# A change to a kernel

A Trainium2 kernel in Tile for eight cores. Each change is traced through the code before it is run; then its result is given, and at the end why.

## The inputs

From the reference program:

~~~python
D_MODEL = 2048
BATCH = 1
SEQ = 256
DEPTH = 1
CHUNK = 64
Q_BLOCK = 128
D_CONV = D_MODEL // 2
CONV_GROUPS = 8
CONV_K = 3
QK_NOPE = 128
QK_ROPE = 64
V_HEAD = 128
MLA_HEADS = (D_MODEL // 2) // V_HEAD
D_ATTN_OUT = MLA_HEADS * V_HEAD
Q_LORA = D_MODEL // 4
KV_LORA = D_MODEL // 4
ROPE_THETA = 10000.0
D_MIX = D_CONV + D_ATTN_OUT
IN_SPLIT_SIZES = (D_CONV, D_CONV, D_CONV, Q_LORA, KV_LORA, QK_ROPE)
IN_COLS = sum(IN_SPLIT_SIZES)
PEER_HEADS = 8
PEER_N_KEYS = 128
PEER_N_EXPERTS = PEER_N_KEYS * PEER_N_KEYS
PEER_QDIM = 256
PEER_TOPK = 16
PEER_TOKEN_BLOCK = 128
N_MOD = 6
EPS = 1e-6
NEG_INF = -1e30
kernel_name = 'hybrid_conv_mla_peer_adaln_block'
_drawn_inputs = setup_float32
def setup_float32(seed: int = 0) -> dict:
    key = jax.random.key(0)
    ks = jax.random.split(key, 20)
    f32 = jnp.float32
    nrm = lambda k, shape, s: jax.random.normal(k, shape, f32) * s
    gain = lambda k, shape: 1.0 + 0.02 * jax.random.normal(k, shape, f32)
    L = DEPTH
    return {
        'x': jax.random.normal(ks[0], (BATCH, SEQ, D_MODEL), f32),
        'c': jax.random.normal(ks[1], (BATCH, D_MODEL), f32),
        'w_ada': nrm(ks[2], (L, D_MODEL, N_MOD * D_MODEL), 0.5 * D_MODEL ** -0.5),
        'b_ada': nrm(ks[3], (L, N_MOD * D_MODEL), 0.02),
        'g_norm_mix': gain(ks[4], (L, D_MODEL)),
        'w_in': nrm(ks[5], (L, D_MODEL, IN_COLS), D_MODEL ** -0.5),
        'conv_w': nrm(ks[6], (L, CONV_K, D_CONV), CONV_K ** -0.5),
        'g_q_lat': gain(ks[7], (L, Q_LORA)),
        'w_uq': nrm(ks[8], (L, Q_LORA, MLA_HEADS * (QK_NOPE + QK_ROPE)), Q_LORA ** -0.5),
        'g_kv_lat': gain(ks[9], (L, KV_LORA)),
        'w_ukv': nrm(ks[10], (L, KV_LORA, MLA_HEADS * (QK_NOPE + V_HEAD)), KV_LORA ** -0.5),
        'g_out_conv': gain(ks[11], (L, D_CONV)),
        'g_out_attn': gain(ks[12], (L, D_ATTN_OUT)),
        'w_out': nrm(ks[13], (L, D_MIX, D_MODEL), D_MIX ** -0.5),
        'g_norm_ffn': gain(ks[14], (L, D_MODEL)),
        'peer_w_q': nrm(ks[15], (L, D_MODEL, PEER_HEADS * PEER_QDIM), D_MODEL ** -0.5),
        'peer_sub_keys': nrm(ks[16], (L, PEER_HEADS, 2, PEER_N_KEYS, PEER_QDIM // 2), (PEER_QDIM // 2) ** -0.5),
        'peer_u': nrm(ks[17], (L, PEER_N_EXPERTS, D_MODEL), D_MODEL ** -0.5),
        'peer_v': nrm(ks[18], (L, PEER_N_EXPERTS, D_MODEL), PEER_HEADS ** -0.5),
        'g_final': gain(ks[19], (D_MODEL,)),
    }
def setup_float32(seed=0):
    import zlib
    import numpy as np
    out = dict(_drawn_inputs(seed))
    spreads = {}
    factors = {'g_norm_mix': 6.227,
     'g_q_lat': 8.0,
     'g_kv_lat': 8.0,
     'g_out_conv': 53.746,
     'g_out_attn': 21.419,
     'g_norm_ffn': 24.758,
     'g_final': 24.733}
    for name, (base, spread) in spreads.items():
        noise = np.random.default_rng([zlib.crc32(name.encode()), seed]).standard_normal(out[name].shape)
        drawn = base * np.exp(spread * noise) if base else spread * noise
        out[name] = __import__('jax').numpy.asarray(drawn.astype(out[name].dtype))
    for name, factor in factors.items():
        out[name] = (out[name] * factor).astype(out[name].dtype)
    return out
def setup_inputs():
    return {k: jnp.asarray(v).astype(jnp.bfloat16) for k, v in setup_float32(0).items()}
~~~

## The kernel

This version passes the check below. Parts that the changes do not touch are left out, as marked.

~~~python
import numpy as np
from concourse import mybir
import concourse.bass as bass
BF = mybir.dt.bfloat16
F32 = mybir.dt.float32
U32 = mybir.dt.uint32
AF = mybir.ActivationFunctionType
ALU = mybir.AluOpType
AX = mybir.AxisListType
ALL = ("core_a", "core_b", "hbm")
GRP = [list(range(8))]
EPS = 1e-6
BIG = 1e30
SETA = "natural_log_exp_and_others"
def input_shard_spec():
    return {
# ... lines 17 to 25 left out
        "peer_sub_keys": (None, ALL, None, None, None),
# ... lines 27 to 29 left out
def _tables():
# ... lines 31 to 33 left out
    rope = np.concatenate([cos, cos, -sin, sin], 0).astype(np.float32)
# ... lines 35 to 51 left out
    return rope, sel, tab, sqt
def kernel(tc, ins, outs):
    nc = tc.nc
    V, S, T, G = nc.vector, nc.scalar, nc.tensor, nc.gpsimd
    out = outs[0]
    def exchange(items, kind, split=False):
        with tc.collective(replica_groups=GRP, shared_outs=[o for o, _, _ in items], sems=len(items) if split else 1) as cc:
            if split:
                incs = [cc.remote_dma_broadcast_einops(o, i, remote_sem=r, **{kind: pat}) for r, (o, i, pat) in zip(cc.sems, items)]
                for r, n, (o, _, _) in zip(cc.sems, incs, items):
                    cc.wait_inc(r, n, acquire=[o])
                return
            (r,) = cc.sems
            tot = 0
            for o, i, pat in items:
                tot += cc.remote_dma_broadcast_einops(o, i, remote_sem=r, **{kind: pat})
            cc.wait_inc(r, tot, acquire=[o for o, _, _ in items])
    rope_np, sel_np, tab_np, sqt_np = _tables()
    rope_d = nc.inline_tensor(rope_np, name="ropetab")
    tab_d = nc.inline_tensor(tab_np, name="tabtab")
    sqt_d = nc.inline_tensor(sqt_np, name="sqttab")
    sel_d = nc.inline_tensor(sel_np, name="seltab")
    pid = nc.sync.partition_id()
    from contextlib import ExitStack
    es = ExitStack()
    psT = es.enter_context(tc.psum_pool(name="psT", bufs=2))
    psA = es.enter_context(tc.psum_pool(name="psA", bufs=5))
    psWcm = tc.psum_pool(name="psW", bufs=1)
    psW = psWcm.__enter__()
    WRM = psW.tile([128, 512], F32, name="WRM")
    tpn = [0]
    psX = []
    def tp():
        tpn[0] += 1
        if psX and tpn[0] % 3 == 0:
            return psX[0].tile([128, 1024], BF, name="tpx", tag="tpx")
        return psT.tile([128, 1024], BF, name="tp", tag="tp")
    def pa():
        return psA.tile([128, 512], F32, name="pa", tag="pa")
    P = es.enter_context(tc.sbuf_pool(name="P", bufs=1, side="left"))
    F2cm = tc.sbuf_pool(name="F2", bufs=1, side="left")
    F2 = F2cm.__enter__()
    F1cm = tc.sbuf_pool(name="F1", bufs=1, side="right")
    F1 = F1cm.__enter__()
    es.enter_context(tc.manual_schedule())
    IOTF = P.tile([128, 128], F32, name="IOTF")
# ... lines 98 to 107 stand in the diff
    X = F1.tile([128, 2, 2048], BF, name="X")
# ... lines 109 to 117 stand in the diff
    load_ada(F2, 0, "adm", 3)
    load_ada(F2, 1, "adm", 3)
    winv = ins["w_in"][0].rearrange("(k p) n -> p k n", p=128)
    WL = F1.tile([128, 16, 128], BF, name="WL")
    nc.sync.dma_start(out=WL[:], in_=winv[:, :, bass.ds(3072 + pid * 128, 128)])
    S.preload_act_table_set(SETA)
    IDF = P.tile([128, 128], F32, name="IDF")
    V.memset(IDF[:], 0.0)
    G.affine_select(out=IDF[:], in_=IDF[:], pattern=[[-1, 128]], compare_op=ALU.not_equal, fill=1.0, base=0, channel_multiplier=1)
    RTB = P.tile([12, 128], BF, name="RTB")
    RT2 = P.tile([32, 128], BF, name="RT2")
    V.memset(RT2[:], 0.0)
    bav = ins["b_ada"][0].rearrange("(a x) -> a x", a=6)
    pidG = nc.gpsimd.partition_id()
    for b in range(2):
        G.dma_start(out=RTB[6 * b:6 * b + 6], in_=bav[:, bass.ds(pidG * 256 + b * 128, 128)])
    G.dma_start(out=RT2[0:2], in_=ins["g_norm_ffn"][0].rearrange("(k p) -> k p", p=128))
    G.dma_start(out=RT2[4:8], in_=ins["g_q_lat"][0].rearrange("(k p) -> k p", p=128))
    G.dma_start(out=RT2[8:12], in_=ins["g_kv_lat"][0].rearrange("(k p) -> k p", p=128))
    G.dma_start(out=RT2[2:4], in_=ins["g_final"][:].rearrange("(k p) -> k p", p=128))
    G.dma_start(out=RT2[12:13], in_=ins["g_out_conv"][:, :])
    G.dma_start(out=RT2[13:14], in_=ins["g_out_attn"][:, :])
    G.dma_start(out=RT2[14:17], in_=ins["conv_w"][0])
    IDB = P.tile([128, 128], BF, name="IDB")
    V.tensor_copy(out=IDB[:], in_=IDF[:])
    ONEF = P.tile([128, 128], F32, name="ONEF")
    V.memset(ONEF[:], 1.0)
    ONEB = P.tile([128, 128], BF, name="ONEB")
    V.memset(ONEB[:], 1.0)
    EPST = P.tile([128, 1], F32, name="EPST")
    V.memset(EPST[:], EPS)
    QM = P.tile([1, 128], BF, name="QM")
    V.memset(QM[:, 0:64], 1.0)
    V.memset(QM[:, 64:128], 0.0)
    KM = P.tile([1, 256], BF, name="KM")
    V.memset(KM[:, 0:192], 0.0)
    V.memset(KM[:, 192:256], -BIG)
    pidV = nc.vector.partition_id()
    def rsqrt(dst, src, tmp, n):
        S.activation(out=tmp, in_=src, func=AF.Ln, scale=1.0 / n, bias=EPST[:src.shape[0], 0:1])
        S.activation(out=dst, in_=tmp, func=AF.Exp, scale=-0.5)
    def warm(n):
        for _ in range(n):
            T.matmul(WRM[:], lhsT=IDB[:], rhs=IDB[:, None, :].to_broadcast([128, 4, 128]), start=True, stop=True)
    tp1 = tp()
    T.transpose(tp1[:, 0:32], RT1[:], IDB[0:32, 0:32])
    VT1 = P.tile([128, 32], F32, name="VT1")
    V.tensor_copy(out=VT1[:], in_=tp1[:, 0:32])
    cc_ = P.tile([128, 16], F32, name="cc_")
    CHL = P.tile([128, 16, 2], BF, name="CHL")
    V.tensor_scalar_max(cc_[:], VT1[:, 0:16], -80.0)
    S.activation(out=cc_[:], in_=cc_[:], func=AF.Exp, scale=-1.0)
    V.tensor_scalar_add(cc_[:], cc_[:], 1.0)
    V.reciprocal(out=cc_[:], in_=cc_[:])
    V.tensor_tensor(out=cc_[:], in0=cc_[:], in1=VT1[:, 0:16], op=ALU.mult)
    V.tensor_copy(out=CHL[:, :, 0], in_=cc_[:])
    V.tensor_tensor(out=CHL[:, :, 1], in0=cc_[:], in1=CHL[:, :, 0], op=ALU.subtract)
    MODL = P.tile([128, 6, 2], F32, name="MODL")
    VTB = P.tile([128, 12], F32, name="VTB")
    def gemv_half(a, ps, hf):
        for b in range(2):
            for k in range(8 * hf, 8 * hf + 8):
                T.matmul(ps[b][:, 0:2], lhsT=AD[a][:, k, b * 128:(b + 1) * 128], rhs=CHL[:, k], start=k == 0, stop=k == 15)
    def mod_fin(a, ps):
        for b in range(2):
            V.tensor_reduce(out=MODL[:, a, b:b + 1], in_=ps[b][:, 0:2], axis=AX.X, op=ALU.add)
        V.tensor_tensor(out=MODL[:, a], in0=MODL[:, a], in1=VTB[:].rearrange("p (b a) -> p a b", b=2)[:, a], op=ALU.add)
    def mod_part(a):
        ps = [pa(), pa()]
        gemv_half(a, ps, 0)
        gemv_half(a, ps, 1)
        mod_fin(a, ps)
    warm(9)
    psm0 = [pa(), pa()]
    gemv_half(0, psm0, 0)
    tp2 = tp()
    T.transpose(tp2[:, 0:12], RTB[:], IDB[0:12, 0:12])
    V.tensor_copy(out=VTB[:], in_=tp2[:, 0:12])
    gemv_half(0, psm0, 1)
    mod_fin(0, psm0)
    psm1 = [pa(), pa()]
    gemv_half(1, psm1, 0)
    gemv_half(1, psm1, 1)
# ... lines 201 to 207 stand in the diff
    V.tensor_copy(out=VT2[:], in_=tp3[:, 0:32])
    GLC = P.tile([128, 1], F32, name="GLC")
    V.tensor_copy(out=GLC[:], in_=VT2[:, bass.ds(pidV + 4, 1)])
    nc.sync.dma_start(out=X[:, 0], in_=xv[:, 0])
    nc.sync.dma_start(out=X[:, 1], in_=xv[:, 1])
    WR = F1.tile([128, 16, 64], BF, name="WR")
    nc.sync.dma_start(out=WR[:], in_=winv[:, :, 4096:4160])
    WUQ = F2.tile([128, 4, 256], BF, name="WUQ")
    WUK = F2.tile([128, 4, 256], BF, name="WUK")
    nc.sync.dma_start(out=WUQ[:, :, 0:192], in_=ins["w_uq"][0].rearrange("(r i) n -> i r n", i=128))
    nc.sync.dma_start(out=WUK[:], in_=ins["w_ukv"][0].rearrange("(r i) n -> i r n", i=128))
    XO = F2.tile([128, 2, 256], BF, name="XO")
    nc.sync.dma_start(out=XO[:], in_=xv[:, :, bass.ds(pid * 256, 256)])
    SEL = P.tile([16, 384], F32, name="SEL")
    nc.sync.dma_start(out=SEL[:], in_=sel_d[:, :])
    ROPE = F2.tile([128, 256], F32, name="ROPE")
    nc.sync.dma_start(out=ROPE[:], in_=rope_d[:, :])
    WC = F1.tile([128, 3, 16, 128], BF, name="WC")
    nc.sync.dma_start(out=WC[:, 1], in_=winv[:, :, bass.ds(1024 + pid * 128, 128)])
    nc.sync.dma_start(out=WC[:, 2], in_=winv[:, :, bass.ds(2048 + pid * 128, 128)])
    XT = F1.tile([128, 16, 2, 128], BF, name="XT")
    A1 = P.tile([128, 8, 2], F32, name="A1")
    A1f = A1[:].rearrange("p r b -> p (r b)")
    SHB = P.tile([128, 16, 2], BF, name="SHB")
    ZH = F1.tile([128, 16, 257], BF, name="ZH")
    WH = F1.tile([128, 16, 128], BF, name="WH")
    WLo = F1.tile([128, 16, 128], BF, name="WLo")
    RH2 = F1.tile([128, 16, 128], BF, name="RH2")
    def x_half(u):
        for hf in range(2):
            t = tp()
            for j in range(8):
                k = hf * 8 + j
                T.transpose(t[:, j * 128:(j + 1) * 128], X[:, u, k * 128:(k + 1) * 128], IDB[:])
            (V.tensor_copy if hf or u else S.copy)(out=XT[:, hf * 8:hf * 8 + 8, u], in_=t[:].rearrange("p (j t) -> p j t", j=8))
    warm(5)
    V.tensor_scalar_add(A1[:], MODG[:, :, 2:4], 1.0)
    V.tensor_tensor(out=A1[:], in0=A1[:], in1=VT1[:, 16:32].rearrange("p (r b) -> p r b", b=2), op=ALU.mult)
    shv = MODG[:, :, 0:2]
    shh = SHB[:, :, 0].rearrange("p (r b) -> p r b", b=2)
    w32s = []
    def w_mult(g):
        ks = slice(4 * g, 4 * g + 4)
        w32 = F1.tile([128, 4, 128], F32, name="w32", bufs=2)
        w32s.append(w32)
        V.tensor_tensor(out=w32[:], in0=WL[:, ks], in1=A1f[:, ks, None].to_broadcast([128, 4, 128]), op=ALU.mult)
        S.copy(out=WH[:, ks], in_=w32[:])
    def w_lo(g, eng):
        ks = slice(4 * g, 4 * g + 4)
        eng.tensor_tensor(out=WLo[:, ks], in0=w32s[g][:], in1=WH[:, ks], op=ALU.subtract)
    for g in range(4):
        w_mult(g)
        if g == 1:
            w_lo(0, V)
            w_lo(1, G)
    V.tensor_copy(out=shh, in_=shv)
    w_lo(2, V)
    w_lo(3, G)
    V.tensor_tensor(out=SHB[:, :, 1].rearrange("p (r b) -> p r b", b=2), in0=shv, in1=shh, op=ALU.subtract)
    V.tensor_copy(out=ZH[:, :, 256].rearrange("p (r b) -> p r b", b=2), in_=shv)
    def zh(g, eng):
        ks = slice(4 * g, 4 * g + 4)
        eng.tensor_tensor(out=ZH[:, ks, 0:256], in0=XT[:, ks].rearrange("p k u t -> p k (u t)"), in1=A1f[:, ks, None].to_broadcast([128, 4, 256]), op=ALU.mult)
    x_half(0)
    SQJ = F1.tile([128, 2048], BF, name="SQJ")
    ss1 = P.tile([128, 2], F32, name="ss1")
    lt2 = P.tile([128, 2], F32, name="lt2")
    S.activation(out=SQJ[:], in_=X[:, 0], func=AF.Square, accum_out=ss1[:, 0:1])
    S.activation(out=SQJ[:], in_=X[:, 1], func=AF.Square, accum_out=ss1[:, 1:2])
    rsqrt(ss1[:], ss1[:], lt2[:], 2048.0)
    warm(6)
    r32 = F1.tile([128, 16, 64], F32, name="r32")
    G.tensor_tensor(out=r32[:], in0=WR[:], in1=A1f[:, :, None].to_broadcast([128, 16, 64]), op=ALU.mult)
    def xk(k):
        return XT[:, k].rearrange("p u t -> p (u t)")
    BC = P.tile([128, 8], F32, name="BC")
    pL = pa()
    pB_ = pa()
    for k in range(16):
        T.matmul(pB_[:, 0:2], lhsT=WL[:, k], rhs=SHB[:, k], start=k == 0, stop=k == 15)
    def lat_mm(u, ks=range(16)):
        for k in ks:
            T.matmul(pL[:, u * 128:(u + 1) * 128], lhsT=WH[:, k], rhs=XT[:, k, u], start=k == 0, stop=False)
            T.matmul(pL[:, u * 128:(u + 1) * 128], lhsT=WLo[:, k], rhs=XT[:, k, u], start=False, stop=k == 15)
    DG = F1.tile([128, 2, 128], F32, name="DG")
    RS = F1.tile([128, 256], F32, name="RS")
    pr = pa()
    x_half(1)
    lat_mm(0)
    V.tensor_reduce(out=BC[:, 0:1], in_=pB_[:, 0:2], axis=AX.X, op=ALU.add)
    V.tensor_tensor(out=BC[:, 5:6], in0=BC[:, 0:1], in1=GLC[:], op=ALU.mult)
    zh(2, V)
    zh(0, G)
    for u in range(2):
        V.tensor_scalar_mul(DG[:, u], IDF[:], ss1[:, u:u + 1])
    zh(3, V)
    lat_mm(1, range(12))
    T.matmul(pr[:, 256:512], lhsT=ONEF[:], rhs=DG[:].rearrange("p u t -> p (u t)"), start=True, stop=True)
    lat_mm(1, range(12, 16))
    S.copy(out=RH2[:, :, 0:64], in_=r32[:])
    G.tensor_tensor(out=RH2[:, :, 64:128], in0=r32[:], in1=RH2[:, :, 0:64], op=ALU.subtract)
    G.tensor_copy(out=WUQ[:, :, 192:224], in_=WUQ[:, :, 160:192])
    G.tensor_copy(out=WUQ[:, :, 224:256], in_=WUQ[:, :, 128:160])
    S.copy(out=RS[:], in_=pr[:, 256:512])
    Lr = F1.tile([128, 256], F32, name="Lr")
    Lg = F1.tile([128, 256], F32, name="Lg")
    sqL = F1.tile([128, 256], F32, name="sqL")
    LT = F2.tile([128, 2, 256], BF, name="LT")
    SQ2 = F1.tile([1, 256], F32, name="SQ2")
    V.tensor_tensor(out=Lr[:], in0=pL[:, 0:256], in1=RS[:], op=ALU.mult)
    S.activation(out=LT[:, 0], in_=Lr[:], func=AF.Identity, scale=GLC[:, 0:1], bias=BC[:, 5:6])
    V.tensor_scalar(out=Lg[:], in0=Lr[:], scalar1=BC[:, 0:1], scalar2=GLC[:, 0:1], op0=ALU.add, op1=ALU.mult)
    S.activation(out=sqL[:], in_=Lr[:], func=AF.Square, bias=BC[:, 0:1])
# ... lines 321 to 356 stand in the diff
        eng.tensor_tensor(out=t1[:], in0=ps[0:64, 0:256], in1=ROPE[0:64], op=ALU.mult)
        eng.tensor_tensor(out=t2[:], in0=ps[64:128, 0:256], in1=ROPE[64:128], op=ALU.mult)
        eng.tensor_tensor(out=t1[:], in0=t1[:], in1=t2[:], op=ALU.add)
        return t1
    MC = F2.tile([128, 256], BF, name="MC")
    MA = F2.tile([128, 256], BF, name="MA")
    cgs = F1.tile([128, 256], F32, name="cgs")
    th = F1.tile([128, 256], F32, name="th")
    Z = F1.tile([128, 258], F32, name="Z")
# ... lines 366 to 376 stand in the diff
        T.matmul(pS[:, 258 + u:259 + u], lhsT=SG[:, u * 128:(u + 1) * 128], rhs=SEL[0:8, 0:1], start=True, stop=True)
    T.matmul(pS[:, 0:256], lhsT=SEL[0:8, 128:256], rhs=SG[:], start=True, stop=True)
    pKn, pQr = pa(), pa()
    for r in range(8):
        T.matmul(pKn[:, 0:256], lhsT=WUK[:, r // 2, 0:128], rhs=LG[:, 4 + r // 2, r % 2], start=r == 0, stop=r == 7)
    for r in range(8):
        T.matmul(pQr[:, 0:256], lhsT=WUQ[:, r // 2, 128:256], rhs=LG[:, r // 2, r % 2], start=r == 0, stop=r == 7)
# ... lines 384 to 423 stand in the diff
    mx = F2.tile([128, 2], F32, name="mx")
# ... lines 425 to 434 stand in the diff
        qs = slice(b * 128, b * 128 + 128)
        ps = pss_[b]
        mm = [(QM[:], KM[:, 256 - nk:256]), (QNH[:, qs], KNH[:, 0:nk]), (QNH[:, qs], KNL[:, 0:nk]),
# ... lines 438 to 445 stand in the diff
        V.scalar_tensor_tensor(out=mx[:, b:b + 1], in0=mx[:, b:b + 1], scalar=-1.0, in1=rqs[:, b:b + 1], op0=ALU.mult, op1=ALU.mult)
# ... lines 447 to 453 stand in the diff
        V.reciprocal(out=sm[:, b:b + 1], in_=sm[:, b:b + 1])
# ... lines 455 to 466 stand in the diff
    V.scalar_tensor_tensor(out=yc[:], in0=Z[:, 2:258], scalar=VT2[:, 16:17], in1=yc[:], op0=ALU.mult, op1=ALU.add)
    def gn_sq(src):
        q = F2.tile([128, 256], BF, name="gsq", bufs=2)
        r_ = F2.tile([128, 256], F32, name="gr", bufs=2)
        S.activation(out=q[:], in_=src, func=AF.Square)
        ps = pa()
        T.matmul(ps[:, 0:256], lhsT=ONEB[:], rhs=q[:], start=True, stop=True)
        rsqrt(r_[:], ps[:, 0:256], r_[:], 128.0)
        return r_
    pO = pa()
# ... lines 477 to 501 stand in the diff
    US, UT = {}, {}
    def u_load(i):
        US[i] = UST.tile([128, 2048], BF, name="us", tag="us")
        for c in range(4):
            nc.sync.dma_start(out=US[i][:, c * 512:(c + 1) * 512], in_=ins["peer_u"][0, i * 128:(i + 1) * 128, c * 512:(c + 1) * 512])
    def u_half(i, hf):
        if hf == 0:
            UT[i] = UV.tile([128, 16, 128], BF, name="ut", tag="uv")
        t = tp()
        for k in range(8):
# ... lines 512 to 535 stand in the diff
            T.matmul(pY[b][:, 0:256], lhsT=WO[:, 8 + r, b * 128:(b + 1) * 128], rhs=MGA[:, r], start=r == 0, stop=False)
# ... lines 537 to 542 stand in the diff
        V.tensor_scalar_mul(YI[:, b, 0:256], XNT[:, b], GF[:, b:b + 1])
    pq = pa()
    for b in range(2):
# ... lines 546 to 587 stand in the diff
    V.tensor_copy(out=KT[:], in_=pk[:, 0:256].rearrange("p (s n) -> p s n", s=2))
    PRE = L.tile([128, 16, 256], BF, name="PRE")
    UB = L.tile([128, 16], F32, name="UB")
    def a_half(i, hf):
        if hf == 0:
            AP[i] = pa()
        ps = AP[i]
        for k in range(8 * hf, 8 * hf + 8):
            T.matmul(ps[:, 0:257], lhsT=UT[i][:, k], rhs=yk(k, 257), start=k == 0, stop=k == 15)
        if hf == 1:
            V.tensor_tensor(out=PRE[:, i], in0=ps[:, 0:256], in1=R2[:], op=ALU.mult)
            V.tensor_copy(out=UB[:, i:i + 1], in_=ps[:, 256:257])
    AP = {}
    u_load(3)
    GT = [L.tile([128, 8, 16, 16], BF, name=f"GT{u}") for u in range(2)]
    S2 = L.tile([128, 2, 2, 128], BF, name="S2")
    v16 = L.tile([128, 2, 2, 16], F32, name="v16")
    LSs = L.tile([128, 2, 3, 16], F32, name="LSs")
    b16 = L.tile([128, 2, 16], F32, name="b16")
    zz = L.tile([128, 2], F32, name="zz")
    eb = L.tile([128, 2, 2, 16], F32, name="eb")
    def topk():
        pSc = pa()
        for u in range(2):
            for s in (1, 0):
                o_ = pSc[:, (u * 2 + s) * 128:(u * 2 + s + 1) * 128]
                T.matmul(o_, lhsT=QH[:, s, u * 128:(u + 1) * 128], rhs=KT[:, s], start=True, stop=False)
                T.matmul(o_, lhsT=QL[:, s, u * 128:(u + 1) * 128], rhs=KT[:, s], start=False, stop=True)
        m8 = L.tile([128, 4, 8], F32, name="m8")
        for i in range(4):
            V.max(out=m8[:, i], in_=pSc[:, i * 128:(i + 1) * 128])
        sc = L.tile([128, 2, 2, 128], F32, name="sc")
        scf = sc[:].rearrange("p u s n -> p (u s) n")
        V.tensor_tensor(out=scf, in0=pSc[:].rearrange("p (i n) -> p i n", i=4), in1=m8[:, :, 0:1].to_broadcast([128, 4, 128]), op=ALU.subtract)
        V.tensor_copy(out=S2[:, :, 0], in_=sc[:, :, 1])
        V.tensor_tensor(out=S2[:, :, 1], in0=sc[:, :, 1], in1=S2[:, :, 0], op=ALU.subtract)
        V.tensor_tensor(out=sc[:, :, 1], in0=S2[:, :, 0], in1=S2[:, :, 1], op=ALU.add)
        sd = L.tile([128, 2, 2, 128], F32, name="sd")
        ix = L.tile([128, 2, 16], U32, name="ix")
        cand = L.tile([128, 2, 16, 16], F32, name="cand")
        cd2 = L.tile([128, 2, 16, 16], F32, name="cd2")
# ... lines 629 to 635 left out
        V.tensor_tensor(out=cand[:], in0=v16[:, :, 0, :, None].to_broadcast([128, 2, 16, 16]), in1=v16[:, :, 1, None, :].to_broadcast([128, 2, 16, 16]), op=ALU.add)
# ... lines 637 to 644 left out
        for u in range(2):
            V.tensor_scalar(out=c2s[u], in0=cus[u], scalar1=b16[:, u, 15:16], scalar2=BIG, op0=ALU.is_lt, op1=ALU.mult)
        V.tensor_tensor(out=cd2[:], in0=cd2[:], in1=v16[:, :, 1, None, :].to_broadcast([128, 2, 16, 16]), op=ALU.add)
        V.tensor_reduce(out=LSs[:, :, 2], in_=cd2[:], axis=AX.X, op=ALU.min)
# ... lines 649 to 651 left out
        V.tensor_copy(out=LSs[:, :, 0], in_=ix[:])
    def gates1():
        S.activation(out=eb[:, :, 0], in_=b16[:], func=AF.Exp)
        S.activation(out=eb[:, :, 1], in_=v16[:, :, 0], func=AF.Exp)
        V.tensor_reduce(out=zz[:], in_=eb[:, :, 0], axis=AX.X, op=ALU.add)
        V.reciprocal(out=zz[:], in_=zz[:])
        V.tensor_tensor(out=LSs[:, :, 1], in0=eb[:, :, 1], in1=zz[:, :, None].to_broadcast([128, 2, 16]), op=ALU.mult)
# ... lines 659 to 661 left out
    G.tensor_copy(out=REP[:], in_=SEL[:, 256:384])
    def lists():
        pl = pa()
# ... lines 665 to 667 left out
        V.tensor_copy(out=LS[:].rearrange("p u s j -> p (u s j)"), in_=pl[0:48, 0:256])
        items = [(RH[8 * hl:8 * hl + 8, u], S2[:, u, hl], "R (S j) n -> S R j n") for u in range(2) for hl in range(2)]
        items += [(LD[q][:], LS[16 * q:16 * q + 16], "R a u S j -> S (R a) u j") for q in range(3)]
        exchange(items, "rearrange")
    GSt, Gst = {}, {}
    def g_a(qq):
        u, q = divmod(qq, 4)
        if q == 0:
            GSt[u] = L.tile([128, 8, 16, 16], BF, name="GS", bufs=2)
        j0 = q * 4
        pe2 = pa()
        T.matmul(pe2[:], lhsT=REP[:], rhs=RH[:, u, j0:j0 + 4].rearrange("p j n -> p (j n)"), start=True, stop=True)
        e2 = L.tile([128, 4, 128], BF, name="e2", bufs=2)
        S.activation(out=e2[:], in_=pe2[:].rearrange("p (j n) -> p j n", j=4), func=AF.Exp)
        Rm = L.tile([128, 4, 128], BF, name="Rm", bufs=2)
        P1 = L.tile([128, 4, 128], BF, name="P1", bufs=2)
        for j in range(4):
            V.tensor_scalar(out=P1[:, j], in0=IOT[:], scalar1=LD[0][:, u, j0 + j:j0 + j + 1], scalar2=LD[1][:, u, j0 + j:j0 + j + 1], op0=ALU.is_equal, op1=ALU.mult)
        for j in range(4):
            V.scalar_tensor_tensor(out=Rm[:, j], in0=pe2[:, j * 128:(j + 1) * 128], scalar=LD[2][:, u, j0 + j:j0 + j + 1], in1=e2[:, j], op0=ALU.is_ge, op1=ALU.mult)
        Gst[qq] = (Rm, P1)
    def g_b(qq):
# ... lines 690 to 692 left out
        pgm = pa()
        for j in range(4):
            T.matmul(pgm[:, j * 128:(j + 1) * 128], lhsT=Rm[:, j], rhs=P1[:, j], start=True, stop=True)
        S.copy(out=GSv[:, :, 4 * q:4 * q + 4].rearrange("p i t -> p t i"), in_=pgm[:].rearrange("p (t i) -> p t i", t=4))
        if q == 3:
            exchange([(GT[u][:], GSt[u][:], "R p S a t -> S p R a t")], "rearrange")
    VTl = {}
    def v_load(n):
        q, g = divmod(n, 4)
        VTl[n] = UV.tile([128, 4, 512], BF, name="vt", tag="uv")
        for c in range(4):
            r0 = g * 512 + c * 128
            nc.sync.dma_start(out=VTl[n][:, c], in_=ins["peer_v"][0, r0:r0 + 128, q * 512:(q + 1) * 512])
# ... lines 706 to 709 left out
    def last_prep1():
        XN = L.tile([128, 2, 256], F32, name="XN", tag="qt")
        px = pa()
# ... lines 713 to 715 left out
        S.copy(out=XN[:], in_=px[:].rearrange("p (u d) -> p u d", u=2))
        exchange([(XNF0[:], XN[:], "R (S j) u d -> S (R j) u d")], "rearrange")
    def last_prep1b():
# ... lines 719 to 722 left out
        G.tensor_copy(out=W2[:], in_=TAB[:, 128:264])
    GAl = []
    def last_prep2():
        GC = L.tile([128, 4], F32, name="GC")
        V.tensor_copy(out=GC[:, 0:2], in_=MODL[:, 5])
        V.tensor_copy(out=GC[:, 2:4], in_=VT2[:, 2:4])
        pc_ = pa()
        T.transpose(pc_[0:4, 0:128], GC[:], IDF[:])
        GCT = L.tile([4, 128], F32, name="GCT")
        V.tensor_copy(out=GCT[:], in_=pc_[0:4, 0:128])
        GA = L.tile([32, 128], F32, name="GA")
        GAl.append(GA)
        exchange([(GA[:], GCT[:], "R q p -> S (R q) p")], "repeat")
    def last_prep3():
        GA = GAl[0]
        pg = pa()
        for q in range(4):
            T.matmul(pg[:, q * 128:(q + 1) * 128], lhsT=SQT[:, q * 128:(q + 1) * 128], rhs=GA[:], start=True, stop=True)
        V.tensor_copy(out=GB[:], in_=pg[:])
    hooks = {}
    def at(unit, fn, *a):
        hooks.setdefault(unit, []).append((fn, a))
# ... lines 745 to 753 left out
    at(24, mod_part, 5)
# ... lines 755 to 758 left out
    def gelu(i):
        S.activation(out=PRE[:, i], in_=PRE[:, i], func=AF.Gelu, bias=UB[:, i:i + 1])
    def g_mult(u, i):
        av = PRE[:, i, u * 128:(u + 1) * 128].rearrange("p (r j) -> p r j", r=8)
        V.tensor_tensor(out=av, in0=av, in1=GT[u][:, :, i], op=ALU.mult)
# ... lines 764 to 769 left out
    for i in range(16):
        if i + 1 < 16:
            u_half(i + 1, 0)
        run(2 * i)
        a_half(i, 0)
        if i + 1 < 16:
            u_half(i + 1, 1)
            if i + 4 < 16:
                u_load(i + 4)
        a_half(i, 1)
        run(2 * i + 1)
        if i == 4:
            load_ada(L, 5, "ad5", 1)
# ... lines 783 to 789 left out
    psX.clear()
    psF = [tp()[:].bitcast(F32), tp()[:].bitcast(F32)]
    RPs = {}
    def v_mm(u, q, ps, ks, cols=slice(0, 512)):
        for i in ks:
            T.matmul(ps[:, cols], lhsT=PRE[:, i, u * 128:(u + 1) * 128], rhs=VTl[q * 4 + i // 4][:, i % 4, cols], start=i == 0, stop=i == 15)
    def v_out(u, q, ps, eng):
        PO = L.tile([128, 512], BF, name="PO", bufs=2)
        (S.copy if eng is S else V.tensor_copy)(out=PO[:], in_=ps[:])
        RPs[u, q] = L.tile([128, 512], BF, name="RP", bufs=4)
        exchange([(RPs[u, q][:], PO[:], "R (S j) n -> S (R j) n")], "rearrange")
    def v_chunk(u, q, eng):
        ps = pa()
        v_mm(u, q, ps, range(16))
        v_out(u, q, ps, eng)
    def v_sum(u, q):
        for hf in range(2):
            s = 2 * q + hf
            T.matmul(psF[u][:, 0:256], lhsT=W2[:, 7 - s:135 - s], rhs=RPs[u, q][:, hf * 256:(hf + 1) * 256], start=s == 0, stop=s == 7)
    fst = {}
    def fin_1(u):
        fo = L.tile([128, 256], F32, name="fo", bufs=2)
        fj = L.tile([128, 256], F32, name="fj")
        ss = L.tile([128, 2], F32, name="ss", bufs=2)
        fst[u] = (fo, ss)
        V.tensor_tensor(out=fo[:], in0=psF[u][:, 0:256], in1=GB[:, 0:256], op=ALU.mult)
        V.tensor_tensor(out=fo[:], in0=fo[:], in1=XNF[:, u], op=ALU.add)
        S.activation(out=fj[:], in_=fo[:], func=AF.Square, accum_out=ss[:, 0:1])
        V.tensor_tensor(out=fo[:], in0=fo[:], in1=GB[:, 256:512], op=ALU.mult)
    def fin_2(u):
        fo, ss = fst[u]
        FO = L.tile([128, 256], BF, name="FO", bufs=2)
        ps = pa()
        T.matmul(ps[:, 0:1], lhsT=TAB[:, 0:128], rhs=ss[:, 0:1], start=True, stop=True)
        rsqrt(ss[:, 1:2], ps[:, 0:1], ss[:, 1:2], 1.0)
        V.tensor_scalar_mul(FO[:], fo[:], ss[:, 1:2])
        FG = L.tile([128, 8, 256], BF, name="FG")
        exchange([(FG[:], FO[:], "R p f -> S p R f")], "repeat")
# ... lines 828 to 843 left out
    ps12 = pa()
# ... lines 845 to 854 left out
    es.close()
~~~

## The check

Each version is built for the chip and then run in the instruction-level simulator with its race detector on. The run must end, and the outputs must be finite and agree with the reference within bounds. A version can fail by a data race, a semaphore race, a deadlock, NaN or inf, wrong values, a read of memory that it has not written, or a refusal by the build. The simulator fills memory that was never written with NaN and refuses most reads of bytes that still belong to an earlier tile. Tile gives a tile its slot at its first write; tiles of one tag take their slots in the order in which the code first writes them, while other ready work may be reordered; a deadlock over slots is found when the kernel is built.

## Change 1, to the kernel above

~~~diff
--- before.py
+++ after.py
@@ -98,10 +98,11 @@
     IOT = P.tile([128, 128], BF, name="IOT")
     GD = P.tile([1, 64], BF, name="GD")
     gate_n = [0]
-    def gate(ap):
+    GDF = P.tile([1, 64], F32, name="GDF")
+    def gate(ap, f32=False):
         n = gate_n[0]
         gate_n[0] += 1
-        nc.sync.dma_start(out=GD[0:1, n:n + 1], in_=ap)
+        nc.sync.dma_start(out=(GDF if f32 else GD)[0:1, n:n + 1], in_=ap)
     RT1 = P.tile([32, 128], BF, name="RT1")
     S.dma_start(out=RT1[0:16], in_=ins["c"][0].rearrange("(k p) -> k p", p=128))
     S.dma_start(out=RT1[16:32], in_=ins["g_norm_mix"][0].rearrange("(k p) -> k p", p=128))
@@ -109,9 +110,10 @@
     xv = ins["x"][0].rearrange("(u p) d -> p u d", p=128)
     adav = ins["w_ada"][0].rearrange("(k p) n -> p k n", p=128)
     AD = {}
-    def load_ada(pool, a, tag, bufs=2):
-        AD[a] = pool.tile([128, 16, 256], BF, name=f"ad{a}", tag=tag, bufs=bufs)
-        for hf in range(2):
+    def load_ada(pool, a, tag, bufs=2, hfs=(0, 1)):
+        if a not in AD:
+            AD[a] = pool.tile([128, 16, 256], BF, name=f"ad{a}", tag=tag, bufs=bufs)
+        for hf in hfs:
             nc.sync.dma_start(
                 out=AD[a][:, 8 * hf:8 * hf + 8],
                 in_=adav[:, 8 * hf:8 * hf + 8, bass.ds(a * 2048 + pid * 256, 256)])
@@ -201,7 +203,7 @@
     mod_fin(1, psm1)
     MODG = P.tile([128, 8, 4], F32, name="MODG")
     exchange([(MODG[:], MODL[:, 0:2].rearrange("p a b -> p (a b)"), "R p f -> S p R f")], "repeat")
-    gate(MODL[0:1, 1, 0:1].bitcast(BF)[:, 0:1])
+    gate(MODL[0:1, 1, 0:1], True)
     tp3 = tp()
     T.transpose(tp3[:, 0:32], RT2[:], IDB[0:32, 0:32])
     VT2 = P.tile([128, 32], F32, name="VT2")
@@ -321,36 +323,38 @@
     V.tensor_tensor(out=LT[:, 1], in0=Lg[:], in1=LT[:, 0], op=ALU.subtract)
     for k in range(4, 8):
         S.activation(out=ZH[:, k, 0:256], in_=xk(k), func=AF.Identity, scale=A1f[:, k:k + 1])
-    warm(5)
-    pss = pa()
-    T.matmul(pss[0:1, 0:256], lhsT=ONEF[:, 0:1], rhs=sqL[:], start=True, stop=True)
-    V.tensor_copy(out=SQ2[:], in_=pss[0:1, 0:256])
-    def conv_mm(j, p_):
-        for k in range(16):
+    def conv_mm(j, p_, ks=range(16)):
+        for k in ks:
             T.matmul(p_[:, 0:257], lhsT=WC[:, j, k], rhs=ZH[:, k, 0:257], start=k == 0, stop=k == 15)
     pR = pa()
     pRb = pa()
     for k in range(16):
         T.matmul(pRb[0:64, 0:2], lhsT=WR[:, k], rhs=SHB[:, k], start=k == 0, stop=k == 15)
-    for k in range(16):
-        T.matmul(pR[:, 0:256], lhsT=RH2[:, k], rhs=xk(k), start=k == 0, stop=k == 15)
+    for k in range(8):
+        T.matmul(pR[:, 0:256], lhsT=RH2[:, k], rhs=xk(k), start=k == 0, stop=False)
+    pss = pa()
+    T.matmul(pss[0:1, 0:256], lhsT=ONEF[:, 0:1], rhs=sqL[:], start=True, stop=True)
+    V.tensor_copy(out=SQ2[:], in_=pss[0:1, 0:256])
+    for k in range(8, 16):
+        T.matmul(pR[:, 0:256], lhsT=RH2[:, k], rhs=xk(k), start=False, stop=k == 15)
+    pC = pa()
+    conv_mm(1, pC)
     LG = F2.tile([128, 8, 2, 256], BF, name="LG")
     SG = F2.tile([8, 256], F32, name="SG")
     exchange([(LG[:], LT[:], "R p a t -> S p R a t"), (SG[:], SQ2[:], "R p t -> S (R p) t")], "repeat")
-    gate(SQ2[0:1, 0:1].bitcast(BF)[:, 0:1])
+    gate(SQ2[0:1, 0:1], True)
     nc.sync.dma_start(out=WC[:, 0], in_=winv[:, :, bass.ds(pid * 128, 128)])
-    load_ada(F2, 2, "adm", 3)
-    load_ada(F2, 4, "adm", 3)
     WO = F2.tile([128, 16, 256], BF, name="WO")
     wov = ins["w_out"][0].rearrange("(k p) n -> p k n", p=128)
     nc.sync.dma_start(out=WO[:, 8:16], in_=wov[:, 8:16])
+    nc.sync.dma_start(out=WO[:, 0:8], in_=wov[:, 0:8])
+    load_ada(F2, 2, "adm", 3)
+    load_ada(F2, 4, "adm", 3, (0,))
     WQ = P.tile([128, 16, 256], BF, name="WQ")
     wqv = ins["peer_w_q"][0].rearrange("(k p) n -> p k n", p=128)
     def wq_load(*cs):
         for c in cs:
             nc.sync.dma_start(out=WQ[:, 4 * c:4 * c + 4], in_=wqv[:, 4 * c:4 * c + 4])
-    nc.sync.dma_start(out=WO[:, 0:8], in_=wov[:, 0:8])
-    wq_load(0, 1)
     def rope(ps, eng=V):
         t1 = F2.tile([64, 256], F32, name="rp1", bufs=2)
         t2 = F2.tile([64, 256], F32, name="rp2", bufs=2)
@@ -366,11 +370,23 @@
     yc = F1.tile([128, 256], F32, name="yc")
     krs = F1.tile([128, 256], F32, name="krs")
     krl_ = F1.tile([64, 256], F32, name="krl_")
+    KA = F2.tile([128, 256], BF, name="KA")
+    KB = F2.tile([128, 256], BF, name="KB")
+    G.memset(Z[:, 0:2], 0.0)
     V.tensor_reduce(out=BC[0:64, 4:5], in_=pRb[0:64, 0:2], axis=AX.X, op=ALU.add)
     S.copy(out=krl_[:], in_=pR[64:128, 0:256])
     V.tensor_tensor(out=krs[0:64], in0=pR[0:64, 0:256], in1=krl_[:], op=ALU.add)
     V.tensor_tensor(out=krs[0:64], in0=krs[0:64], in1=RS[0:64], op=ALU.mult)
     V.tensor_scalar_add(krs[0:64], krs[0:64], BC[0:64, 4:5])
+    S.copy(out=krs[96:128], in_=krs[0:32])
+    V.tensor_copy(out=krs[64:96], in_=krs[32:64])
+    krf = rope(krs)
+    S.copy(out=KA[0:64], in_=krf[:])
+    V.tensor_copy(out=BC[:, 1:2], in_=pC[:, 256:257])
+    V.tensor_tensor(out=cgs[:], in0=pC[:, 0:256], in1=RS[:], op=ALU.mult)
+    V.tensor_tensor(out=KA[64:128], in0=krf[:], in1=KA[0:64], op=ALU.subtract)
+    S.copy(out=KB[64:128], in_=KA[0:64])
+    S.copy(out=KB[0:64], in_=KA[64:128])
     pS = pa()
     for u in range(2):
         T.matmul(pS[:, 256 + u:257 + u], lhsT=SG[:, u * 128:(u + 1) * 128], rhs=SEL[0:8, 128:129], start=True, stop=True)
@@ -384,40 +400,28 @@
     pQn = pa()
     for r in range(8):
         T.matmul(pQn[:, 0:256], lhsT=WUQ[:, r // 2, 0:128], rhs=LG[:, r // 2, r % 2], start=r == 0, stop=r == 7)
-    pC = pa()
-    conv_mm(1, pC)
+    pH = pa()
+    conv_mm(2, pH)
     RB = F2.tile([128, 260], F32, name="RB")
     knf = F2.tile([128, 256], F32, name="knf")
     QNH = F2.tile([128, 256], BF, name="QNH")
     QNL = F2.tile([128, 256], BF, name="QNL")
     KNH = F2.tile([128, 256], BF, name="KNH")
     KNL = F2.tile([128, 256], BF, name="KNL")
-    KA = F2.tile([128, 256], BF, name="KA")
-    KB = F2.tile([128, 256], BF, name="KB")
     QA = F2.tile([128, 256], BF, name="QA")
     SCL = float(192.0 ** -0.5)
     rqs = F2.tile([128, 2], F32, name="rqs")
-    S.activation(out=RB[:], in_=pS[:, 0:260], func=AF.Ln, scale=1.0 / 512.0, bias=EPST[:])
-    S.copy(out=krs[96:128], in_=krs[0:32])
-    S.activation(out=RB[:], in_=RB[:], func=AF.Exp, scale=-0.5)
-    G.tensor_copy(out=krs[64:96], in_=krs[32:64])
-    krf = rope(krs, G)
+    rsqrt(RB[:], pS[:, 0:260], RB[:], 512.0)
+    S.activation(out=cgs[:], in_=cgs[:], func=AF.Identity, bias=BC[:, 1:2])
     V.tensor_tensor(out=knf[:], in0=pKn[:, 0:256], in1=RB[:, 0:256], op=ALU.mult)
     S.copy(out=KNH[:], in_=knf[:])
     qrf = rope(pQr)
     V.tensor_tensor(out=KNL[:], in0=knf[:], in1=KNH[:], op=ALU.subtract)
-    S.copy(out=KA[0:64], in_=krf[:])
     S.copy(out=QA[0:64], in_=qrf[:])
-    G.tensor_tensor(out=KA[64:128], in0=krf[:], in1=KA[0:64], op=ALU.subtract)
     S.copy(out=QNH[:], in_=pQn[:, 0:256])
     V.tensor_tensor(out=QA[64:128], in0=qrf[:], in1=QA[0:64], op=ALU.subtract)
     V.tensor_tensor(out=QNL[:], in0=pQn[:, 0:256], in1=QNH[:], op=ALU.subtract)
     V.tensor_scalar_mul(rqs[:], RB[:, 258:260], SCL)
-    S.copy(out=KB[64:128], in_=KA[0:64])
-    G.tensor_copy(out=KB[0:64], in_=KA[64:128])
-    G.memset(Z[:, 0:2], 0.0)
-    V.tensor_copy(out=BC[:, 1:2], in_=pC[:, 256:257])
-    V.tensor_tensor(out=cgs[:], in0=pC[:, 0:256], in1=RS[:], op=ALU.mult)
     VS = F2.tile([128, 2, 128], BF, name="VS")
     PT0 = F2.tile([128, 256], BF, name="PT0")
     PT1 = F2.tile([128, 128], BF, name="PT1")
@@ -425,10 +429,6 @@
     sm = F2.tile([128, 2], F32, name="sm")
     pe = F2.tile([128, 2, 256], F32, name="pe")
     pb = F2.tile([128, 2, 256], BF, name="pb")
-    pV = pa()
-    for u in range(2):
-        for r in range(8):
-            T.matmul(pV[:, u * 128:(u + 1) * 128], lhsT=LG[:, 4 + r // 2, r % 2, u * 128:(u + 1) * 128], rhs=WUK[:, r // 2, 128:256], start=r == 0, stop=r == 7)
     pss_ = [pa(), pa()]
     for b in (1, 0):
         nk = 128 * (b + 1)
@@ -438,8 +438,12 @@
               (QA[:, qs], KA[:, 0:nk]), (QA[:, qs], KB[:, 0:nk]), (QNL[:, qs], KNH[:, 0:nk])]
         for n, (q_, k_) in enumerate(mm):
             T.matmul(ps[:, 0:nk], lhsT=q_, rhs=k_, start=n == 0, stop=n == len(mm) - 1)
-    pH = pa()
-    conv_mm(2, pH)
+    pV = pa()
+    for u in range(2):
+        for r in range(8):
+            T.matmul(pV[:, u * 128:(u + 1) * 128], lhsT=LG[:, 4 + r // 2, r % 2, u * 128:(u + 1) * 128], rhs=WUK[:, r // 2, 128:256], start=r == 0, stop=r == 7)
+    V.tensor_copy(out=BC[:, 2:3], in_=pH[:, 256:257])
+    V.tensor_tensor(out=th[:], in0=pH[:, 0:256], in1=RS[:], op=ALU.mult)
     for b in (1, 0):
         nk = 128 * (b + 1)
         V.reduce_max(out=mx[:, b:b + 1], in_=pss_[b][:, 0:nk], axis=AX.X)
@@ -447,7 +451,8 @@
         S.activation(out=pe[:, b, 0:nk], in_=pss_[b][:, 0:nk], func=AF.Exp, scale=rqs[:, b:b + 1], bias=mx[:, b:b + 1], accum_out=sm[:, b:b + 1])
     for u in range(2):
         S.activation(out=VS[:, u], in_=pV[:, u * 128:(u + 1) * 128], func=AF.Identity, scale=RB[:, 256 + u:257 + u])
-    S.activation(out=cgs[:], in_=cgs[:], func=AF.Identity, bias=BC[:, 1:2])
+    pB = pa()
+    conv_mm(0, pB, range(4))
     tpp = tp()
     for b in (1, 0):
         nk = 128 * (b + 1)
@@ -455,12 +460,9 @@
         V.tensor_scalar_mul(pb[:, b, 0:nk], pe[:, b, 0:nk], sm[:, b:b + 1])
         for kk in range(b + 1):
             T.transpose(tpp[:, (b + kk) * 128:(b + kk + 1) * 128], pb[:, b, kk * 128:(kk + 1) * 128], IDB[:])
-    pB = pa()
-    conv_mm(0, pB)
+    conv_mm(0, pB, range(4, 10))
     S.copy(out=PT0[:], in_=tpp[:, 0:256])
-    S.copy(out=PT1[:], in_=tpp[:, 256:384])
-    V.tensor_copy(out=BC[:, 2:3], in_=pH[:, 256:257])
-    V.tensor_tensor(out=th[:], in0=pH[:, 0:256], in1=RS[:], op=ALU.mult)
+    V.tensor_copy(out=PT1[:], in_=tpp[:, 256:384])
     V.scalar_tensor_tensor(out=Z[:, 2:258], in0=th[:], scalar=BC[:, 2:3], in1=cgs[:], op0=ALU.add, op1=ALU.mult)
     V.tensor_scalar_mul(yc[:], Z[:, 0:256], VT2[:, 14:15])
     V.scalar_tensor_tensor(out=yc[:], in0=Z[:, 1:257], scalar=VT2[:, 15:16], in1=yc[:], op0=ALU.mult, op1=ALU.add)
@@ -477,25 +479,24 @@
     T.matmul(pO[:, 0:128], lhsT=VS[:, 0], rhs=PT0[:, 0:128], start=True, stop=True)
     T.matmul(pO[:, 128:256], lhsT=VS[:, 0], rhs=PT0[:, 128:256], start=True, stop=False)
     T.matmul(pO[:, 128:256], lhsT=VS[:, 1], rhs=PT1[:], start=False, stop=True)
+    conv_mm(0, pB, range(10, 16))
+    r_a = gn_sq(pO[:, 0:256])
     V.tensor_copy(out=BC[:, 3:4], in_=pB[:, 256:257])
     V.tensor_tensor(out=th[:], in0=pB[:, 0:256], in1=RS[:], op=ALU.mult)
+    V.scalar_tensor_tensor(out=MA[:], in0=pO[:, 0:256], scalar=VT2[:, 13:14], in1=r_a[:], op0=ALU.mult, op1=ALU.mult)
     V.scalar_tensor_tensor(out=yc[:], in0=th[:], scalar=BC[:, 3:4], in1=yc[:], op0=ALU.add, op1=ALU.mult)
-    r_a = gn_sq(pO[:, 0:256])
-    mod_part(2)
-    V.scalar_tensor_tensor(out=MA[:], in0=pO[:, 0:256], scalar=VT2[:, 13:14], in1=r_a[:], op0=ALU.mult, op1=ALU.mult)
-    warm(4)
+    warm(2)
     r_c = gn_sq(yc[:])
     V.scalar_tensor_tensor(out=MC[:], in0=yc[:], scalar=VT2[:, 12:13], in1=r_c[:], op0=ALU.mult, op1=ALU.mult)
+    mod_part(2)
     MGA = F2.tile([128, 8, 256], BF, name="MGA")
     MGC = F2.tile([128, 8, 256], BF, name="MGC")
     exchange([(MGA[:], MA[:], "R p t -> S p R t"), (MGC[:], MC[:], "R p t -> S p R t")], "repeat", split=True)
     gate(MA[0:1, 0:1])
-    wq_load(2)
     gate(MC[0:1, 0:1])
-    load_ada(F2, 3, "adm", 3)
-    wq_load(3)
+    load_ada(F2, 4, "adm", 3, (1,))
+    wq_load(0, 1, 2)
     SK = P.tile([128, 2, 128], BF, name="SK")
-    nc.sync.dma_start(out=SK[:], in_=ins["peer_sub_keys"][0, 0].rearrange("s n d -> n s d"))
     F1cm.__exit__(None, None, None)
     UV = es.enter_context(tc.sbuf_pool(name="UV", bufs=18, side="right", reuse_waits="tile"))
     UST = es.enter_context(tc.sbuf_pool(name="UST", bufs=3, side="right", reuse_waits="tile"))
@@ -512,24 +513,22 @@
             kk = hf * 8 + k
             T.transpose(t[:, k * 128:(k + 1) * 128], US[i][:, kk * 128:(kk + 1) * 128], IDB[:])
         S.copy(out=UT[i][:, hf * 8:hf * 8 + 8], in_=t[:].rearrange("p (k e) -> p k e", k=8))
-    u_load(0)
     xt_ = tp()
     for b in range(2):
         for u in range(2):
             T.transpose(xt_[:, b * 256 + u * 128:b * 256 + u * 128 + 128], XO[:, u, b * 128:(b + 1) * 128], IDB[:])
     XTO = P.tile([128, 2, 256], BF, name="XTO")
     V.tensor_copy(out=XTO[:], in_=xt_[:, 0:512].rearrange("p (b t) -> p b t", b=2))
-    mod_part(4)
     GF = P.tile([128, 2], F32, name="GF")
-    V.tensor_scalar_add(GF[:], MODL[:, 4], 1.0)
-    V.tensor_tensor(out=GF[:], in0=GF[:], in1=VT2[:, 0:2], op=ALU.mult)
+    psm4 = [pa(), pa()]
+    gemv_half(4, psm4, 0)
     YI = P.tile([128, 2, 256], BF, name="YI")
     YG = P.tile([128, 8, 2, 258], BF, name="YG")
     XNT = P.tile([128, 2, 256], F32, name="XNT")
     sqx = P.tile([128, 2, 256], BF, name="sqx")
     SQ3 = P.tile([1, 256], F32, name="SQ3")
     SG3 = P.tile([8, 256], F32, name="SG3")
-    warm(10)
+    warm(6)
     pY = [pa(), pa()]
     for b in range(2):
         for r in range(8):
@@ -537,6 +536,10 @@
     for b in range(2):
         for r in range(8):
             T.matmul(pY[b][:, 0:256], lhsT=WO[:, r, b * 128:(b + 1) * 128], rhs=MGC[:, r], start=False, stop=r == 7)
+    gemv_half(4, psm4, 1)
+    mod_fin(4, psm4)
+    V.tensor_scalar_add(GF[:], MODL[:, 4], 1.0)
+    V.tensor_tensor(out=GF[:], in0=GF[:], in1=VT2[:, 0:2], op=ALU.mult)
     for b in range(2):
         V.scalar_tensor_tensor(out=XNT[:, b], in0=pY[b][:, 0:256], scalar=MODL[:, 2, b:b + 1], in1=XTO[:, b], op0=ALU.mult, op1=ALU.add)
         S.activation(out=sqx[:, b], in_=XNT[:, b], func=AF.Square)
@@ -546,42 +549,53 @@
         T.matmul(pq[0:1, 0:256], lhsT=ONEB[:, 0:1], rhs=sqx[:, b], start=b == 0, stop=b == 1)
     V.tensor_copy(out=SQ3[:], in_=pq[0:1, 0:256])
     SHG = P.tile([128, 8, 2], F32, name="SHG")
+    exchange([(YG[:, :, :, 0:256], YI[:], "R p b t -> S p R b t"), (SG3[:], SQ3[:], "R p t -> S (R p) t")], "repeat", split=True)
+    gate(SQ3[0:1, 0:1], True)
+    wq_load(3)
+    load_ada(F2, 3, "adm", 3)
+    nc.sync.dma_start(out=SK[:], in_=ins["peer_sub_keys"][0, 0].rearrange("s n d -> n s d"))
+    u_load(0)
+    G.iota(IOTF[:], pattern=[[1, 128]], base=0, channel_multiplier=0, allow_small_or_imprecise_dtypes=True)
+    G.tensor_copy(out=IOT[:], in_=IOTF[:])
+    warm(8)
+    def yk(k, n=256):
+        return YG[:, k // 2, k % 2, 0:n]
+    pr2 = pa()
+    pqs = [pa(), pa()]
+    T.matmul(pr2[:, 0:256], lhsT=ONEF[0:8, :], rhs=SG3[:], start=True, stop=True)
+    for s in range(2):
+        for k in range(16):
+            T.matmul(pqs[s][:, 0:256], lhsT=WQ[:, k, s * 128:(s + 1) * 128], rhs=yk(k), start=k == 0, stop=k == 15)
     mod_part(3)
-    exchange([(YG[:, :, :, 0:256], YI[:], "R p b t -> S p R b t"), (SG3[:], SQ3[:], "R p t -> S (R p) t"), (SHG[:], MODL[:, 3], "R p f -> S p R f")], "repeat", split=True)
-    gate(SQ3[0:1, 0:1].bitcast(BF)[:, 0:1])
+    exchange([(SHG[:], MODL[:, 3], "R p f -> S p R f")], "repeat")
+    gate(MODL[0:1, 3, 0:1], True)
     u_load(1)
     u_load(2)
-    G.iota(IOTF[:], pattern=[[1, 128]], base=0, channel_multiplier=0, allow_small_or_imprecise_dtypes=True)
-    G.tensor_copy(out=IOT[:], in_=IOTF[:])
     F2cm.__exit__(None, None, None)
     L = es.enter_context(tc.sbuf_pool(name="L", bufs=1, side="left", reuse_waits="tile"))
-    u_half(0, 0)
-    u_half(0, 1)
-    warm(9)
-    psWcm.__exit__(None, None, None)
-    psX.append(es.enter_context(tc.psum_pool(name="psX", bufs=1)))
     TAB = L.tile([128, 264], F32, name="TAB")
     SQT = L.tile([32, 512], F32, name="SQT")
     KT = L.tile([128, 2, 128], BF, name="KT")
     R2 = L.tile([128, 256], F32, name="R2")
-    pr2 = pa()
-    T.matmul(pr2[:, 0:256], lhsT=ONEF[0:8, :], rhs=SG3[:], start=True, stop=True)
-    rsqrt(R2[:], pr2[:, 0:256], R2[:], 2048.0)
     qt = L.tile([128, 2, 256], F32, name="qt", tag="qt")
-    pqs = [pa(), pa()]
-    def yk(k, n=256):
-        return YG[:, k // 2, k % 2, 0:n]
     QH = L.tile([128, 2, 256], BF, name="QH")
     QL = L.tile([128, 2, 256], BF, name="QL")
     qb = L.tile([128, 4], F32, name="qb")
+    rsqrt(R2[:], pr2[:, 0:256], R2[:], 2048.0)
+    for s in range(2):
+        V.tensor_tensor(out=qt[:, s], in0=pqs[s][:, 0:256], in1=R2[:], op=ALU.mult)
+    pqb = pa()
+    u_half(0, 0)
+    u_half(0, 1)
     V.tensor_copy(out=YG[:, :, :, 256], in_=SHG[:])
     for s in range(2):
         for k in range(16):
-            T.matmul(pqs[s][:, 0:257], lhsT=WQ[:, k, s * 128:(s + 1) * 128], rhs=yk(k, 257), start=k == 0, stop=k == 15)
-        V.tensor_copy(out=qb[:, s:s + 1], in_=pqs[s][:, 256:257])
-        V.tensor_tensor(out=qt[:, s], in0=pqs[s][:, 0:256], in1=R2[:], op=ALU.mult)
+            T.matmul(pqb[:, s:s + 1], lhsT=WQ[:, k, s * 128:(s + 1) * 128], rhs=YG[:, k // 2, k % 2, 256:257], start=k == 0, stop=k == 15)
+        V.tensor_copy(out=qb[:, s:s + 1], in_=pqb[:, s:s + 1])
         S.activation(out=QH[:, s], in_=qt[:, s], func=AF.Identity, bias=qb[:, s:s + 1])
         V.scalar_tensor_tensor(out=QL[:, s], in0=qt[:, s], scalar=qb[:, s:s + 1], in1=QH[:, s], op0=ALU.add, op1=ALU.subtract)
+    psWcm.__exit__(None, None, None)
+    psX.append(es.enter_context(tc.psum_pool(name="psX", bufs=1)))
     pk = tp()
     for s in range(2):
         T.transpose(pk[:, s * 128:(s + 1) * 128], SK[:, s], IDB[:])
~~~

### Trace

1. Hunks in order.
   - `gate` gains an F32 target `GDF` [1,64] in P, and three existing gates use it.
   - `load_ada` can load halves.
   - `pss` and `conv_mm(1, pC)` move around `pR`.
   - Sync loads are reordered: WO before ad2, ad4 split, and `wq_load(0, 1)` later.
   - The `krs`/`rope`/`KA`/`KB` work moves ahead of `pS` and off GpSimd.
   - `conv_mm(2, pH)` is early, `pV` is later, and `conv_mm(0, pB)` is split 4/6/6.
   - `PT1` is copied by V, and `mod_part(2)` comes after MC.
   - `psm4` is split around `pY`.
   - The YG exchange loses SHG, which gets its own exchange after `mod_part(3)`.
   - `pqs` shrinks to 256 columns, and the bias column goes to the new `pqb`.
   - The psW exit moves after that.

2. Gates. `gate(MODL[0:1, 1, 0:1], True)` copies F32 [1,1] to F32 [1,1], so no cast falls on the sync queue. Columns differ by `n`; MA and MC stay BF into GD. Nobody reads GD or GDF. P grows by 256 bytes; the total cannot be formed from the printed lines.

3. Ring "adm", 3 slots. First writes run ad0, ad1, ad2, ad4 (half 0), ad3. ad4 needs ad0 free, and its last reader is `gemv_half(0, psm0, 1)`, far earlier. ad3 needs ad1 free, likewise early. The second call for ad4 finds `a not in AD` false and writes `[8:16]` of the same tile. Both halves are thus written before `gemv_half(4, psm4, 1)`, and half 0 before `gemv_half(4, psm4, 0)`.

4. Could the sync queue close a cycle?
   - `gate(MC)` holds back ad4's half 1 and WQ 0–2. MC needs pO, yc and pB; pB needs WC[:,0], which is issued after `gate(SQ2)`. None of these needs ad4 or WQ.
   - `gate(SQ3)` holds back WQ 3, ad3, SK and us0. SQ3 needs pq, hence XNT, pY and WO, with `mod_fin(4)` ahead on V. ad4 is queued before this gate.
   - `gate(MODL[0:1, 3, 0:1])` needs ad3 and, on TensorE's queue, pqs with WQ 3; all are issued earlier. The graph points backward throughout.

5. psA, 5 banks, in order of first write.
   - pB_, pL, pr, pRb, pR fill the five.
   - pss takes pB_'s bank (reduced into BC), pC takes pr's (copied to RS), and pS takes pL's (read by `Lr`).
   - pKn takes pss's (SQ2) and pQr takes pRb's (reduced into BC[0:64,4:5]).
   - pQn takes pR's (read by krl_ and krs) and pH takes pC's (BC1, cgs, both now ahead of pS on V).
   - pss_[1] takes pS's (Ln), pss_[0] pKn's (knf), pV pQr's (rope), and pB pQn's (QNH, QNL).
   - pO takes pH's: `th` is written before the softmax loop on V.

   Every releasing read stands earlier in the text than the new first write, so there is no slot cycle.

6. psA, later part. `gn_sq` twice takes pss_[1] and pss_[0]; `mod_part(2)` takes the banks of pV and pB, read by VS and th. psm4 holds two, pY two, and pq is the fifth; `gn_sq`'s banks and pO were read by Ln and MA. Next pr2, pqs0 and pqs1 stay live while `mod_part(3)` takes two, five in all. psm4, pY and pq have been read by then (`mod_fin(4)`, XNT, SQ3). pqb then takes any bank freed by `rsqrt(R2...)`, the `qt` reads or `mod_fin(3)`, all before it. It fits exactly.

7. Do the interleaved accumulation groups disturb each other? pR is split around pss, and pB around the transposes, pO and the other groups. The Trainium skill's PSUM page says `first_mm` clears bits over one bank's quadrants only. pss, tpp and pO are other banks, since two live tiles never share one. pR keeps start only at k == 0 and stop only at k == 15. pB runs 0–3, 4–9, 10–15: each k once, start at 0, stop at 15.

8. pqb has two groups in one bank. Group s=0 finishes its 16 matmuls before s=1 starts, so clearing bits loses no partial sum, and column 0's data stay. V copies `pqb[:, 0:1]` while TensorE may begin s=1 in that bank. Tile's bank tracking serializes a same-bank pair of two engines in a tensor. The same holds for `PT0` on S and `PT1` on V, both reading tpp.

9. YG column 256. `yk(k)` now reads 0:256, which the exchange writes. The bias matmul reads `256:257`, written by `V.tensor_copy(out=YG[:, :, :, 256], in_=SHG[:])`, which acquires SHG from its own exchange. Later `yk(k, 257)` in `a_half` follows too. Column 256 of pqs is never written or read. `qb` is the same dot product as before.

10. K rope on V. krs[0:64] is finished, S fills 96:128 from 0:32, and V fills 64:96 from 32:64. In `rope` the second product reads krs[64:128] with ROPE[64:128], both SBUF inputs starting in quadrant 2; the other operations have both inputs at 0. `KA[64:128]` takes krf and KA[0:64], both at partition 0. No instruction has SBUF inputs in different quadrants, so the VectorE hang condition is absent. S copies KA[0:64] after krf, and V then subtracts: S and V alternate without a cycle. rp1/rp2 have two buffers for two calls. KA and KB are declared before use.

11. The early convolutions. `conv_mm(1, pC)` needs all of ZH: groups 0, 2 and 3 by `zh`, group 1 by the four S activations printed just before, and column 256 by V early. WC[:,1] and [:,2] were loaded early; only j=0 waits for its later load. `cgs` is written by V from pC and then biased by S, before Z reads it. `th` from pH is consumed by Z before pB overwrites it, all on V.

12. F2 and L. After the F2 exit, R2 and qt are first written in L; F2's last readers (WO matmuls, gemv 3, MGA, XO) are all earlier in the text. pr2 and pqs merely stay in PSUM until then. pk is the twelfth `tp()`, still taken from psX, which opens after the psW exit; the printed `warm` calls precede that. us0 waits only on F1 readers, which are done earlier. Lines 828–843 and others are left out.

13. Exchanges. Two items give two semaphores, and the SHG call gets its own collective. MODL[:,3] is written before it, and MODL[:,5] later is another column.

14. Weighing. Nothing printed leads to a failure. The tightest places are the five banks full at `mod_part(3)` and the new column read by pqb. The former is closed by the earlier `mod_fin(4)`, XNT and SQ3 reads, the latter by `V.tensor_copy(out=YG[:, :, :, 256], in_=SHG[:])`. The forecast is that the version passes, with residual risk in the unseen lines and in space.

Verdict before the run: it passes the check (chance of passing: 88 in 100).

### Result

The version passed the check.

## Why change 1 passed

A near version produced NaN or inf:

~~~text
concourse.bass_interp.WorkerFailure: Worker process crashed during simulation: 3 (exit code 1)
Worker 3 raised bass_rust.NonfiniteError: MODL_181 has 1 nan elements, 100%
~~~

From that version to this one:

~~~diff
--- before.py
+++ after.py
@@ -99,8 +99,9 @@
     GD = P.tile([1, 64], BF, name="GD")
     gate_n = [0]
-    def gate(ap):
+    GDF = P.tile([1, 64], F32, name="GDF")
+    def gate(ap, f32=False):
         n = gate_n[0]
         gate_n[0] += 1
-        nc.sync.dma_start(out=GD[0:1, n:n + 1], in_=ap)
+        nc.sync.dma_start(out=(GDF if f32 else GD)[0:1, n:n + 1], in_=ap)
     RT1 = P.tile([32, 128], BF, name="RT1")
     S.dma_start(out=RT1[0:16], in_=ins["c"][0].rearrange("(k p) -> k p", p=128))
@@ -203,5 +204,5 @@
     MODG = P.tile([128, 8, 4], F32, name="MODG")
     exchange([(MODG[:], MODL[:, 0:2].rearrange("p a b -> p (a b)"), "R p f -> S p R f")], "repeat")
-    gate(MODL[0:1, 1, 0:1].bitcast(BF)[:, 0:1])
+    gate(MODL[0:1, 1, 0:1], True)
     tp3 = tp()
     T.transpose(tp3[:, 0:32], RT2[:], IDB[0:32, 0:32])
@@ -342,5 +343,5 @@
     SG = F2.tile([8, 256], F32, name="SG")
     exchange([(LG[:], LT[:], "R p a t -> S p R a t"), (SG[:], SQ2[:], "R p t -> S (R p) t")], "repeat")
-    gate(SQ2[0:1, 0:1].bitcast(BF)[:, 0:1])
+    gate(SQ2[0:1, 0:1], True)
     nc.sync.dma_start(out=WC[:, 0], in_=winv[:, :, bass.ds(pid * 128, 128)])
     WO = F2.tile([128, 16, 256], BF, name="WO")
@@ -550,5 +551,5 @@
     SHG = P.tile([128, 8, 2], F32, name="SHG")
     exchange([(YG[:, :, :, 0:256], YI[:], "R p b t -> S p R b t"), (SG3[:], SQ3[:], "R p t -> S (R p) t")], "repeat", split=True)
-    gate(SQ3[0:1, 0:1].bitcast(BF)[:, 0:1])
+    gate(SQ3[0:1, 0:1], True)
     wq_load(3)
     load_ada(F2, 3, "adm", 3)
@@ -568,5 +569,5 @@
     mod_part(3)
     exchange([(SHG[:], MODL[:, 3], "R p f -> S p R f")], "repeat")
-    gate(MODL[0:1, 3, 0:1].bitcast(BF)[:, 0:1])
+    gate(MODL[0:1, 3, 0:1], True)
     u_load(1)
     u_load(2)
~~~

Cause of the near version's NaN: its gates send an F32 word through a BF view, as in `gate(MODL[0:1, 3, 0:1].bitcast(BF)[:, 0:1])`. That view takes two bytes of a four-byte float: mantissa bits, if the low half comes first. Such bits can form a bf16 NaN pattern although the float is finite. "MODL_181 has 1 nan elements, 100%" fits a one-element read. The MODL gate on part 3 is the likely one, since the kernel before the change already passed with the same view on part 1. The message does not name the gate.

The new version passes because `gate(ap, f32=False)` chooses `GDF`, an F32 tile, and the calls pass the whole word, `gate(MODL[0:1, 3, 0:1], True)`. Source and destination dtypes agree, so the sync queue is asked for no cast, and the word read is the finite value itself. MA and MC are real BF data and stay in `GD`.

The rule is inferred from the message and from the diff, which changes nothing but the gates: a DMA read is checked for NaN in the dtype of its view. The earlier kernel's half-word gates were protected only by their data, since no bit pattern there happened to be a NaN.

On a chip. No chip run of this version is shown, and a pass in the simulator leaves that open.

The trace in hindsight. Step 2 decided the gates: it checked that dtypes match and that nobody reads `GD` or `GDF`. It gave no reason why the F32 path was needed; it missed that a half-word view can itself be a NaN. So the trace closes the bank, slot and queue-order risks but leaves out the one that the near run shows. Recounted: the ad ring (ad4 after ad0, ad3 after ad1), five banks held at `mod_part(3)`, pk as twelfth `tp()`, 256 bytes for `GDF`. Steps 2 and 12 left totals or lines unseen; the pass settles the space and the unprinted lines. The trace named no fault.

To carry over. When a dummy DMA is used only for ordering, check that its view's bits are a finite value in that view's dtype. A bf16 bitcast of an F32 word can be a NaN pattern that depends on the data.
